# A change to a kernel

A Trainium2 kernel in raw Bass. Each change is traced through the code before it is run; then its result is given, and at the end why.

## The inputs

From the reference program:

~~~python
D_MODEL = 2048
BATCH = 1
SEQ = 256
DEPTH = 2
DEC_BATCH = 8
DEC_SEQ = 4
PAST_LEN = 2048
PAGE_SIZE = 128
N_MIXERS = 2
N_A_LAYERS = (DEPTH + 1) // 2
N_B_LAYERS = DEPTH // 2
A_HEADS = 8
A_DK = D_MODEL // (2 * A_HEADS)
A_DV = D_MODEL // A_HEADS
A_CHUNK = 64
B_EXPAND = 2
B_DINNER = B_EXPAND * D_MODEL
B_HEADDIM = 64
B_HEADS = B_DINNER // B_HEADDIM
B_GROUPS = 8
B_DSTATE = 128
B_DCONV = 4
B_CONV_DIM = B_DINNER + 2 * B_GROUPS * B_DSTATE
B_CHUNK = 128
D_FF = 5632
FFN_CONV = 3
EPS = 1e-6
kernel_name = 'hybrid_mlstm_mamba2_convffn_step'
F32 = jnp.float32
_drawn_inputs = setup_inputs
def setup_inputs(seed: int = 0) -> dict:
    key = jax.random.key(seed)
    ks = iter(jax.random.split(key, 48))
    def nrm(shape, scale):
        return scale * jax.random.normal(next(ks), shape, F32)
    a_cols = 2 * A_HEADS * A_DK + 2 * A_HEADS * A_DV + 2 * A_HEADS
    b_cols = B_DINNER + B_CONV_DIM + B_HEADS
    i_bias = nrm((N_A_LAYERS, A_HEADS), 0.1)
    f_bias = jnp.linspace(3.0, 6.0, A_HEADS, dtype=F32)[None] + nrm((N_A_LAYERS, A_HEADS), 0.1)
    dt0 = jnp.exp(jax.random.uniform(next(ks), (N_B_LAYERS, B_HEADS), F32, math.log(1e-3), math.log(1e-1)))
    b_dt_bias = dt0 + jnp.log(-jnp.expm1(-dt0))
    b_A_log = jnp.log(jax.random.uniform(next(ks), (N_B_LAYERS, B_HEADS), F32, 1.0, 16.0))
    return {
        'x_prompt': nrm((BATCH, SEQ, D_MODEL), 1.0),
        'x_sample': nrm((DEC_BATCH, DEC_SEQ, D_MODEL), 1.0),
        'state_mlstm_C': nrm((N_A_LAYERS, DEC_BATCH, A_HEADS, A_DK, A_DV), 0.3),
        'state_mlstm_n': nrm((N_A_LAYERS, DEC_BATCH, A_HEADS, A_DK), 0.3),
        'state_mlstm_m': nrm((N_A_LAYERS, DEC_BATCH, A_HEADS), 1.0),
        'state_ssm': nrm((N_B_LAYERS, DEC_BATCH, B_HEADS, B_HEADDIM, B_DSTATE), 0.5),
        'state_ssm_conv': nrm((N_B_LAYERS, DEC_BATCH, B_DCONV - 1, B_CONV_DIM), 1.0),
        'state_ffn_conv': nrm((DEPTH, DEC_BATCH, FFN_CONV - 1, 2 * D_FF), 1.0),
        'norm_mix': 1.0 + nrm((DEPTH, D_MODEL), 0.05),
        'norm_ffn': 1.0 + nrm((DEPTH, D_MODEL), 0.05),
        'norm_final': 1.0 + nrm((D_MODEL,), 0.05),
        'a_w_in': nrm((N_A_LAYERS, D_MODEL, a_cols), D_MODEL ** -0.5),
        'a_b_if': jnp.concatenate([i_bias, f_bias], axis=-1),
        'a_w_out': nrm((N_A_LAYERS, A_HEADS * A_DV, D_MODEL), (A_HEADS * A_DV) ** -0.5),
        'b_w_in': nrm((N_B_LAYERS, D_MODEL, b_cols), D_MODEL ** -0.5),
        'b_conv_w': nrm((N_B_LAYERS, B_DCONV, B_CONV_DIM), B_DCONV ** -0.5),
        'b_conv_b': nrm((N_B_LAYERS, B_CONV_DIM), 0.02),
        'b_dt_bias': b_dt_bias,
        'b_A_log': b_A_log,
        'b_D': 1.0 + nrm((N_B_LAYERS, B_HEADS), 0.1),
        'b_norm_w': 1.0 + nrm((N_B_LAYERS, B_DINNER), 0.05),
        'b_w_out': nrm((N_B_LAYERS, B_DINNER, D_MODEL), B_DINNER ** -0.5),
        'f_w_up': nrm((DEPTH, D_MODEL, 2 * D_FF), D_MODEL ** -0.5),
        'f_conv_w': nrm((DEPTH, FFN_CONV, 2 * D_FF), FFN_CONV ** -0.5),
        'f_conv_b': nrm((DEPTH, 2 * D_FF), 0.02),
        'f_w_down': nrm((DEPTH, D_FF, D_MODEL), D_FF ** -0.5),
    }
def setup_inputs(seed=0):
    import zlib
    import numpy as np
    out = dict(_drawn_inputs(seed))
    spreads = {}
    factors = {'f_conv_b': 3.875}
    for name, (base, spread) in spreads.items():
        noise = np.random.default_rng([zlib.crc32(name.encode()), seed]).standard_normal(out[name].shape)
        drawn = base * np.exp(spread * noise) if base else spread * noise
        out[name] = __import__('jax').numpy.asarray(drawn.astype(out[name].dtype))
    for name, factor in factors.items():
        out[name] = (out[name] * factor).astype(out[name].dtype)
    return out
~~~

## The kernel

This version passes the check below. Parts that the changes do not touch are left out, as marked.

~~~python
from contextlib import ExitStack
import numpy as np
import concourse.bass as bass
from concourse import mybir
F32 = mybir.dt.float32
F32R = mybir.dt.float32r
ACT = mybir.ActivationFunctionType
ALU = mybir.AluOpType
P = 128
D_MODEL = 2048
KT = D_MODEL // P
TP, NB, SL = 256, 8, 4
TS = NB * SL
T = TP + TS
A_HEADS, A_DK, A_DV = 8, 128, 256
# ... lines 16 to 18 left out
FT = D_FF // P
FH = FT // 2
# ... lines 21 to 26 stand in the diff
C_AOUT = C_AIN + 6 * A_HEADS
C_F0 = C_AOUT + KT
C_FHALF = 2 * FH + 2 * KT
C_BGATE = C_F0 + 2 * C_FHALF
C_BIN = C_BGATE + 1
C_PART = KT // 2
# ... lines 33 to 37 left out
N_FHALF = 2 * FH + KT
N_BIN = N_F0 + 2 * N_FHALF + 1
# ... lines 40 to 45 left out
ED_BIN = ED_F0 + 2 * KT
ED_F1 = ED_BIN + 4 * KT
def b_place(u, p):
    if not u.terms and u.base in (0, B_GROUPS - 1):
        return 0 if u.base == 0 else 12
    return 4 if p == 1 else 8
class Count:
    def __init__(self, base, *terms):
        self.base, self.terms = base, terms
    def plus(self, n):
        return Count(self.base + n, *self.terms)
    def times(self, n):
        return Count(self.base * n, *[(r, s * n) for r, s in self.terms])
    def add(self, reg, step):
        if isinstance(reg, int):
            return Count(self.base + reg * step, *self.terms)
        return Count(self.base, *self.terms, (reg, step))
    def half(self):
        return Count(self.base // 2, *[(r, s // 2) for r, s in self.terms])
    @property
    def value(self):
        v = self.base
        for r, s in self.terms:
            v = r * s + v
        return v
def wait(eng, sem, count):
    if isinstance(count, int):
        count = Count(count)
    if count.base <= 0:
        return
    eng.wait_ge(sem, count.value)
FIRST_DOWN = ((0, 0), (1, 0), (0, 1), (1, 1), (2, 0), (2, 1), (3, 0), (3, 1))
DOWN = ((0, 0), (0, 1), (1, 0), (1, 1), (2, 0), (2, 1), (3, 0), (3, 1))
class Own:
    def __init__(self, eng, sem):
        self.eng, self.sem, self.n = eng, sem, 0
    def mark(self, ins):
        ins.then_inc(self.sem, 1)
# ... lines 84 to 89 left out
def trunk(nc, d, o):
    with ExitStack() as ctx:
        def sb(name, shape, dt=F32, stack=ctx):
            return stack.enter_context(nc.sbuf_tensor(name, shape, dt))
        def sem(name):
# ... lines 95 to 98 left out
        w_raw = sb("w_raw", [P, 2, CH])
        w_hi = sb("w_hi", [P, 2, CH], F32R)
        w_lo = sb("w_lo", [P, 2, CH], F32R)
# ... lines 102 to 145 left out
        with ExitStack() as st:
            act_hi = sb("act_hi", [P, FH, T], F32R, st)
            act_lo = sb("act_lo", [P, FH, T], F32R, st)
# ... lines 149 to 152 left out
            f_act = sb("f_act", [P, 2, T], F32, st)
# ... lines 154 to 189 left out
        b_cm = b_rows[:, 1, :].rearrange("p (b x) -> p b x", x=TS + SL)
        b_cm_of = [b_rows[:, 1, TS * b:TS * (b + 1)] for b in range(NB)]
        b_ys = b_rows[:, 2, 0:P]
        b_th = work[:, :, :].rearrange("p a t -> p (a t)")[:, 0:BP]
# ... lines 194 to 201 stand in the diff
        act_own, dve_own, pool_own, pool_passed, pe_passed = map(sem, (
            "act_own", "dve_own", "pool_own", "pool_passed", "pe_passed"))
        squared, sq_added, mean_ready, var_ready, root_ready = map(sem, (
            "squared", "sq_added", "mean_ready", "var_ready", "root_ready"))
        hn_hi_ready, hn_lo_ready, rstd_ready = map(sem, (
            "hn_hi_ready", "hn_lo_ready", "rstd_ready"))
        a_n_in, ga_exp, ga_onep, ga_ln, ga_logs, ga_rows, ga_turned, ga_done = map(sem, (
            "a_n_in", "ga_exp", "ga_onep", "ga_ln", "ga_logs", "ga_rows", "ga_turned", "ga_done"))
        a_sel_ready, a_scores, a_kv0, a_dlog, a_dexp, a_kv0_tok, a_probs, a_v1, a_v1_tok, a_vmask = map(sem, (
            "a_sel_ready", "a_scores", "a_kv0", "a_dlog", "a_dexp", "a_kv0_tok", "a_probs", "a_v1", "a_v1_tok",
            "a_vmask"))
        a_num, a_htmp, a_hhi, a_hlo, a_cupd, a_cadd, a_cp_ready = map(sem, (
            "a_num", "a_htmp", "a_hhi", "a_hlo", "a_cupd", "a_cadd", "a_cp_ready"))
        a_c_in, a_c_out = [sem("a_c_in0"), sem("a_c_in1")], [sem("a_c_out0"), sem("a_c_out1")]
        picks_ready = sem("picks_ready")
        a_cp_out, a_nm_out, a_steps, a_otanh, a_klow, a_yraw, a_ysr, ga_high, ga_low = map(sem, (
            "a_cp_out", "a_nm_out", "a_steps", "a_otanh", "a_klow", "a_yraw", "a_ysr", "ga_high", "ga_low"))
        f_old_in, f_prefix, f_tap0, f_tap1, f_conved, f_gated, f_silu, f_prod, f_ahi, f_alo, f_kept, f_new_out = map(sem, (
            "f_old_in", "f_prefix", "f_tap0", "f_tap1", "f_conved", "f_gated", "f_silu", "f_prod", "f_ahi", "f_alo",
            "f_kept", "f_new_out"))
        gb_exp, gb_onep, gb_ln, gb_logs, gb_rows, gb_turned, gb_done, gb_high, gb_low = map(sem, (
            "gb_exp", "gb_onep", "gb_ln", "gb_logs", "gb_rows", "gb_turned", "gb_done", "gb_high", "gb_low"))
        b_old_in, b_prefix, b_tap0, b_taps, b_conved, b_tanh, b_silu, b_kept, b_new_out, b_ztanh, b_zready = map(sem, (
            "b_old_in", "b_prefix", "b_tap0", "b_taps", "b_conved", "b_tanh", "b_silu", "b_kept", "b_new_out",
            "b_ztanh", "b_zready"))
        b_cbx, b_cbx_out, b_xt_out, b_xs, b_xs_out, b_bmask, b_selr, b_rowsr, b_dlog, b_dexp, b_wts, b_xwr = map(sem, (
            "b_cbx", "b_cbx_out", "b_xt_out", "b_xs", "b_xs_out", "b_bmask", "b_selr", "b_rowsr", "b_dlog", "b_dexp",
            "b_wts", "b_xwr"))
        gb_faded, gb_spread, b_cmr, b_yraw, b_ysr, b_gsum = map(sem, (
            "gb_faded", "gb_spread", "b_cmr", "b_yraw", "b_ysr", "b_gsum"))
        b_yst, b_decayed, b_sadd, b_spr, b_yg, b_gsq, b_gms, b_gvar, b_groot, b_gn, b_ghi, b_glo = map(sem, (
            "b_yst", "b_decayed", "b_sadd", "b_spr", "b_yg", "b_gsq", "b_gms", "b_gvar", "b_groot", "b_gn", "b_ghi",
            "b_glo"))
        b_s_in, b_sT_in, b_s_out, b_sp_out, b_steps, b_xhigh, b_xlow, b_blow = map(sem, (
            "b_s_in", "b_sT_in", "b_s_out", "b_sp_out", "b_steps", "b_xhigh", "b_xlow", "b_blow"))
        def packed(ap):
            return ap[:, TP:T].rearrange("p (b l) -> p b l", l=SL)
        def f_samples(ap):
            return ap[:, TP + 2:FP].rearrange("p (b l) -> p b l", l=SL + 2)
# ... lines 241 to 247 left out
        N_CONSTS = 16 * len(CONSTS)
        block = ctx.enter_context(nc.Block())
# ... lines 250 to 256 stand in the diff
            for n in range(4):
                sp.dma_start(x[:, 4 * n:4 * n + 4, :], d["x"][:, 4 * n:4 * n + 4, :]).then_inc(x_in[n], 16)
            load(Count(1), d["wa_in"][0], CH)
            for tile, name in CONSTS:
                sp.dma_start(tile[:], d[name]).then_inc(consts_in, 16)
            sp.dma_start(a_n[:], d["a_n"]).then_inc(a_n_in, 16)
# ... lines 263 to 296 left out
            b_in(Count(7), Count(C_BIN + 86))
            b_out(Count(2), Count(C_BIN + 96))
            b_out(Count(3), Count(C_BIN + 104))
            ffn(C_F1, d["wf_up1"], d["wf_down1"])
# ... lines 301 to 309 stand in the diff
                    end = last and k == len(tiles) - 1
# ... lines 311 to 316 stand in the diff
                return nc.tensor.matmul(out, lhs, rhs, start=start, stop=stop, skip_group_check=True)
            def project(c, taken, bank):
                wait(pe, proj_taken, taken)
                gemm(c, bank, hn_hi, hn_lo, range(KT))
            def norm(k):
                wait(pe, sq_added, KT * (k + 1))
                mm(ps[:, M0, 0:T], mean_mat[:], sumsq[:]).then_inc(mean_ready, 1)
# ... lines 324 to 336 left out
            def a_mix(u, p, j):
                q, k, v0, v1 = (a_io[:, p, n, :] for n in range(4))
                if j == 0:
                    wait(pe, a_sel_ready, u.plus(1))
                    wait(pe, proj_taken, u.times(6).plus(1 + 4))
# ... lines 342 to 410 left out
            def out_chunk(c, n0, m, added, hi, lo, tiles, ready=None, ready_at=None):
                for e in range(2):
                    wait(pe, res_added, added.plus(e - 3))
                    gemm(c, (n0 + 2 * m + e) % 4, hi, lo, tiles, at=8 * e, done=e == 1,
                         each=(lambda k: wait(pe, ready, ready_at[k])) if ready is not None and e == 0 else None)
# ... lines 416 to 425 left out
            out_part(Count(C_AOUT + C_PART), N_AOUT, Count(KT), a_out_hi, a_out_lo, range(8, KT), a_hlo, range(9, KT + 1))
            def ffn(layer, c0, n0, ea0, ed0, k):
                def up_four(h, i, first=False):
                    for j in range(4):
# ... lines 430 to 435 stand in the diff
                            gemm(c, bank, hn_hi, hn_lo, range(KT))
                def down_four(h, i, order):
                    for n, (j, q) in enumerate(order):
                        if q == 0:
                            wait(pe, res_added, Count(ed0 + j - 3).add(h, KT).add(i, 4))
                        elif order is FIRST_DOWN and j == 0:
                            wait(pe, f_alo, Count(layer * FT + FH).add(h, FH))
                        gemm(Count(c0 + 2 * FH + n).add(h, C_FHALF).add(i, 8), (n0 + 2 * FH + j) % 4,
                             act_hi, act_lo, range(q * FH // 2, (q + 1) * FH // 2), q == 0, q == 1)
                def half(h, done):
                    with pe.Fori(0, FH // 2 - done) as i:
                        up_four(h, i if done == 0 else i + done)
                    wait(pe, f_alo, Count(layer * FT + FH // 2).add(h, FH))
# ... lines 449 to 530 left out
            def b_group(u, p, c, mixed):
                for j in range(10):
                    wait(pe, proj_taken, u.times(10).plus(EA_BIN + j - 3))
                    gemm(c.plus(j), (N_BIN + 10 * p + j) % 4, hn_hi, hn_lo, range(KT))
                    if mixed is not None:
# ... lines 536 to 538 left out
                        b_mix(mixed, 1 - p, j)
                    elif j == 9:
                        gate_columns_b()
            b_out = b_out_hi, b_out_lo
# ... lines 543 to 552 stand in the diff
                if j < C_PART:
                    out_chunk(Count(C_BIN + 96 + j), N_BIN, j, Count(ED_BIN + 2 * KT + 2 * j), *b_out, range(4, 12),
# ... lines 555 to 559 left out
            norm(4)
        @block.scalar
# ... lines 562 to 571 stand in the diff
            def input_high(k, t):
                A(hn_hi[:, t, :], x[:, t, :], ACT.Copy, scale=norm_w[:, k, t:t + 1] if isinstance(t, int)
                  else norm_w[:, k, bass.ds(t, 1)]).then_inc(hn_hi_ready, 1)
            def new_tile(buf, t, added, sq, k):
                wait(act, res_added, added)
                wait(act, sq_added, sq.plus(-1))
                A(work[:, buf, :], x[:, t.value, :], ACT.Square).then_inc(squared, 1)
                if k is not None:
                    input_high(k, t.value)
            def down(c0, tiles_done, sq0, last=False, k=None):
                def pair(i, tail):
                    for j in range(2):
# ... lines 584 to 614 stand in the diff
                    act.wait_ge(proj_taken, 1)
                    A(a_rows[0:8, 0, :], a_rows[0:8, 0, :], ACT.Identity, bias=a_small[:, 0:1])
# ... lines 617 to 622 left out
                if j == 4:
# ... lines 624 to 629 left out
                    A(a_two[0:8, 0, T:T + TS], a_rows[0:8, 8, TP:T], ACT.Copy).then_inc(ga_high, 1)
            def gate_columns():
                act.wait_ge(ga_turned, 1)
                cols = ps[:, M1, 0:48].rearrange("p (n b h) -> p n h b", n=2, b=3)
                A(a_acol[:, :, 0:2], cols[:, 0, :, 0:2], ACT.Copy)
                A(a_wcol[:, :, 0:2], cols[:, 1, :, 0:2], ACT.Copy)
                A(a_acol[0:TS, :, 2], cols[0:TS, 0, :, 2], ACT.Copy)
                A(a_wcol[0:TS, :, 2], cols[0:TS, 1, :, 2], ACT.Copy).then_inc(ga_done, 1)
                act.wait_ge(ga_done, 1)
            def a_post(u, p, j):
                if j >= 4:
                    wait(act, proj_taken, u.times(6).plus(1 + j + 1))
                    A(a_io[:, p, j, :], a_io[:, p, j, :], ACT.Tanh, scale=0.5).then_inc(a_otanh, 1)
            def a_mix(u, p, j):
                h = u.value
                if j == 1:
# ... lines 646 to 656 left out
                    A(a_vt[0:TS, 2, 0:P], ps[0:TS, M3, 2 * P:3 * P], ACT.Copy).then_inc(a_kv0_tok, 1)
# ... lines 658 to 667 left out
                if j == 3:
                    for e in range(2):
                        wait(act, a_htmp, u.times(2).plus(e + 1))
                        A(a_out_hi[:, u.times(2).plus(e).value, :], a_h[:, e, :], ACT.Copy).then_inc(a_hhi, 1)
                if j == 4:
                    wait(act, a_cupd, u.times(4).plus(1))
                    wait(act, a_cp_out, u.times(16))
                    A(a_nnew[:, h, 0:1], ps[:, M3, A_DV:A_DV + 1], ACT.Copy)
                    A(a_cp[:], ps[:, M3, 0:A_DV], ACT.Copy).then_inc(a_cp_ready, 1)
            def a_head(u, p, mixed):
# ... lines 678 to 691 stand in the diff
                    a_head(Count(2 + n, (i, 2)), n, Count(1 + n, (i, 2)))
# ... lines 693 to 699 stand in the diff
                def half(h):
                    last = layer == 1 and h == 1
                    def pair(i, par, first_pair=False):
                        m = Count(first // 2 + par).add(h, FH).add(i, 2)
                        for j in range(2):
# ... lines 705 to 711 stand in the diff
                                wait(act, f_conved, m.times(2).plus(1 + 4 * (layer + 1)))
                                wait(act, f_alo, m.plus(-1))
                                gate, th = f_u[:, 2 * par, :], f_act[:, par, :]
                                A(th[:, 0:TP], gate[:, 0:TP], ACT.Tanh)
                                A(packed(th), f_samples(gate)[:, :, 0:SL], ACT.Tanh).then_inc(f_gated, 1)
                            wait(act, proj_taken, n.plus(ea0 + 1))
# ... lines 718 to 725 stand in the diff
                    with act.Fori(0, FH // 2 - (h == 0)) as i:
                        for par in range(2):
                            pair(i + 1 if h == 0 else i, par)
                    down(Count(c0 + 2 * FH).add(h, C_FHALF), Count(ed0).add(h, KT),
                         Count(KT * (k + 1)) if h == 1 else None, last, 2 if layer == 0 and h == 1 else None)
# ... lines 731 to 738 stand in the diff
                    own.link(A(b_rows[0:64, 1, :], b_rows[0:64, 1, :], ACT.Identity, bias=b_small[:, 0:1]))
# ... lines 740 to 745 left out
                if j == 8:
                    act.wait_ge(gb_logs, 1)
                    A(b_nac2[0:64, :], b_rows[0:64, 0, :], ACT.Copy).then_inc(gb_high, 1)
# ... lines 749 to 766 left out
            def b_first_tap(u, p, j):
                wait(act, proj_taken, u.times(10).plus(EA_BIN + j + 1))
# ... lines 769 to 785 left out
            def b_mix(u, p, j):
                if j == 1:
# ... lines 788 to 796 left out
                    A(b_bt[0:TS, 2, :], ps[0:TS, M1, 2 * P:3 * P], ACT.Copy).then_inc(b_cbx_out, 1)
                if j in (2, 4, 6, 8):
# ... lines 799 to 811 left out
                    A(b_x3[TS:2 * TS, :], b_xw[0:TS, 2, :], ACT.Copy).then_inc(b_xhigh, 1)
                if j in (3, 5, 7, 9):
# ... lines 814 to 817 left out
                    A(b_sp[:], ps[:, M3, 0:P], ACT.Copy).then_inc(b_spr, 1)
                    wait(act, b_yg, n.plus(1))
                    A(b_io[:, p, 2 + k, :], b_io[:, p, 6 + k, :], ACT.Square).then_inc(b_gsq, 1)
            def b_group_norm(u, p):
                wait(act, b_gvar, u.plus(1))
                A(b_r[:], b_r[:], ACT.Sqrt).then_inc(b_groot, 1)
                for k in range(4):
                    wait(act, b_gn, u.times(4).plus(k + 1))
# ... lines 826 to 842 stand in the diff
                for n in range(2):
                    b_group(Count(2 + n, (i, 2)), n, Count(C_BIN + 20 + 10 * n, (i, C_BTURN)), Count(1 + n, (i, 2)))
                out_part(Count(C_BIN + 40, (i, C_BTURN)))
            b_group(Count(6), 0, Count(C_BIN + 76), Count(5))
# ... lines 847 to 855 stand in the diff
            norm(4)
        @block.vector
        def _(dve):
# ... lines 859 to 868 stand in the diff
                if between is not None:
                    between()
                wait(dve, root_ready, k + 1)
                V.reciprocal(rstd[:], rstd[:]).then_inc(rstd_ready, 1)
                wait(dve, rstd_ready, k + 1)
            def input_low(k, t):
# ... lines 875 to 877 left out
                STT(hn_lo[:, t, :], x[:, t, :], w, hn_hi[:, t, :].bitcast(F32), ALU.mult, ALU.subtract).then_inc(hn_lo_ready, 1)
            def down(c0, n0, last=False, k=None):
                def four(i, tail, order=DOWN):
                    for n, (j, q) in enumerate(order):
                        ahead = tail and j == 3
                        if q == 1:
                            wait(dve, chunk_done, c0.plus(n + 1).add(i, 8))
# ... lines 885 to 917 stand in the diff
            TS_(gate_taps, gate_taps, 0.5, None, ALU.mult)
# ... lines 919 to 921 left out
            TT(fold[:], fold[:], ident[:, 3 * TS:P], ALU.add)
# ... lines 923 to 929 stand in the diff
                if j == 0:
# ... lines 931 to 943 left out
                if j == 5:
# ... lines 945 to 948 left out
                    TT(a_two[32:40, 0, T:T + TS], row(8)[:, TP:T], high[:, 0, T:T + TS], ALU.subtract).then_inc(ga_low, 1)
                if j == 2:
# ... lines 951 to 960 left out
                    V.tensor_copy(a_mnew[:, 1:], packed(row(7))[:, :, SL - 1]).then_inc(ga_logs, 1)
# ... lines 962 to 965 left out
            def a_mix(u, p, j):
                h = u.value
                q = a_io[:, p, 0, TP:T]
                if j == 1:
# ... lines 970 to 972 left out
                    STT(a_dec[0:TS, TP + P:SC], ps[0:TS, M1, TP:T], a_acol[0:TS, h, 2:3], future[0:TS, TP + P:SC],
                        ALU.subtract, ALU.max).then_inc(a_dlog, 1)
# ... lines 975 to 982 left out
                if j == 2:
                    wait(dve, a_v1_tok, u.plus(1))
                    TT(a_k3[2 * TS:3 * TS, :], a_kw[0:TS, 2, :], a_k3[0:TS, :].bitcast(F32), ALU.subtract)
                    TT(a_v3[TS:2 * TS, :], a_vt[0:TS, 2, :], a_v3[0:TS, :].bitcast(F32), ALU.subtract).then_inc(a_klow, 1)
                    wait(dve, a_otanh, u.times(2).plus(2))
                    a_link(u, 3, TS_(a_io[:, p, 4:6, :], a_io[:, p, 4:6, :], 0.5, 0.5, ALU.mult, ALU.add))
                if j == 3:
# ... lines 990 to 997 left out
                    for e in range(2):
                        n = u.times(2).plus(e)
                        wait(dve, a_hhi, n.plus(1))
                        TT(a_out_lo[:, n.value, :], a_h[:, e, :], a_out_hi[:, n.value, :].bitcast(F32),
                           ALU.subtract).then_inc(a_hlo, 1)
# ... lines 1003 to 1022 left out
            def a_take(u, p, j):
# ... lines 1024 to 1026 left out
                wait(dve, chunk_done, c.plus(1))
                STT(a_io[:, p, j, :], ps[:, c.base % 4, 0:T], A_DK ** -0.5 if j == 1 else 1.0, rstd[:], ALU.mult,
                    ALU.mult).then_inc(proj_taken, 1)
            def a_head(u, p, mixed):
                for j in range(6):
# ... lines 1032 to 1038 stand in the diff
                    a_take(u, p, j)
# ... lines 1040 to 1052 stand in the diff
                    a_head(Count(2 + n, (i, 2)), n, Count(1 + n, (i, 2)))
            for j in range(C_PART):
# ... lines 1055 to 1058 left out
            def ffn(layer, c0, n0, ea0, k):
                first = 2 * FT * layer
# ... lines 1061 to 1069 left out
                for s in range(4):
                    V.memset(f_pad[:, s, 0:2], 0.0).then_inc(f_conved, 1)
                def half(h):
                    last = layer == 1 and h == 1
                    def pair(i, par, first_pair=False):
                        m = Count(first // 2 + par).add(h, FH).add(i, 2)
                        for j in range(2):
                            s = 2 * par + j
                            n = Count(s).add(h, 2 * FH).add(i, 4)
# ... lines 1079 to 1092 stand in the diff
                                STT(prod[:, 0:TP], prod[:, 0:TP], 1.0, g[:, 0:TP], ALU.add, ALU.mult)
                                STT(packed(prod), packed(prod), 1.0, f_samples(g)[:, :, 0:SL], ALU.add,
                                    ALU.mult).then_inc(f_silu, 1)
                            wait(dve, proj_taken, n.plus(ea0 + 1))
                            wait(dve, f_tap0, n.plus(first + 1))
                            w = lambda tap: f_conv[:, layer, n.value, tap:tap + 1]
                            STT(f_u[:, s, 0:FP - 2], f_pad[:, s, 1:FP - 1], w(1), f_u[:, s, 0:FP - 2], ALU.mult,
                                ALU.add).then_inc(f_tap1, 1)
# ... lines 1101 to 1113 stand in the diff
                    with dve.Fori(0, FH // 2 - (h == 0)) as i:
                        for par in range(2):
                            pair(i + 1 if h == 0 else i, par)
                    down(Count(c0 + 2 * FH).add(h, C_FHALF), n0 + 2 * FH, last, 2 if layer == 0 and h == 1 else None)
# ... lines 1118 to 1122 left out
            for s in range(2):
                V.memset(b_pad[:, s, 0:3], 0.0).then_inc(b_conved, 1)
# ... lines 1125 to 1133 stand in the diff
                    dve.wait_ge(gb_exp, 1)
                    TS_(brow(3), brow(2), 1.0, None, ALU.add).then_inc(gb_onep, 1)
# ... lines 1136 to 1146 left out
                if j == 9:
                    dve.wait_ge(gb_high, 1)
                    TT(b_nac2[64:P, :], b_rows[0:64, 0, :], b_nac2[0:64, :].bitcast(F32), ALU.subtract).then_inc(gb_low, 1)
                    dve.wait_ge(gb_faded, 1)
                    TT(b_spread.rearrange("p (h b) -> p h b", b=NB), head_ident[0:64, :].unsqueeze(2).to_broadcast([64, 64, NB]),
                       b_ea4[:, 0, SL - 1:TS:SL].unsqueeze(1).to_broadcast([64, 64, NB]), ALU.mult).then_inc(gb_spread, 1)
                if j == 7:
                    own.link(TS_(b_rows[0:64, 2, 0:TP], b_rows[0:64, 0, 0:TP], -1.0, b_rows[0:64, 0, TP - 1:TP], ALU.mult, ALU.add))
                    end = packed(brow(0))[:, :, SL - 1:SL].to_broadcast([64, NB, SL])
                    TT(packed(brow(2)), end, packed(brow(0)), ALU.subtract).then_inc(gb_logs, 1)
            def b_take(u, p, c, j):
                wait(dve, chunk_done, c.plus(j + 1))
                src = ps[:, (N_BIN + 10 * p + j) % 4, 0:T]
                if j < 6:
                    wait(dve, b_prefix, u.times(6).plus(j + 1))
                    TT(b_pad[:, j % 2, 3:3 + TP], src[:, 0:TP], rstd[:, 0:TP], ALU.mult)
                    TT(b_samples(b_pad[:, j % 2, :])[:, :, 3:], packed(src), packed(rstd), ALU.mult).then_inc(proj_taken, 1)
                else:
                    TT(b_io[:, p, j, :], src, rstd[:], ALU.mult).then_inc(proj_taken, 1)
            def b_post(u, p, j):
                n = u.times(6).plus(j)
                if j < 6:
                    wait(dve, proj_taken, u.times(10).plus(EA_BIN + j + 1))
# ... lines 1170 to 1190 left out
            def b_mix(u, p, j):
                uv = u.value
                if j == 1:
# ... lines 1194 to 1201 left out
                    TT(b_b3[TS:2 * TS, :], b_bt[0:TS, 2, :], b_b3[0:TS, :].bitcast(F32), ALU.subtract).then_inc(b_blow, 1)
# ... lines 1203 to 1218 left out
            def b_weights(u, j):
                if j in (2, 4, 6, 8):
# ... lines 1221 to 1225 left out
                    TT(b_x3[2 * TS:3 * TS, :], b_xw[0:TS, 2, :], b_x3[0:TS, :].bitcast(F32), ALU.subtract).then_inc(b_xlow, 1)
# ... lines 1227 to 1240 left out
            def b_group_norm(u, p):
# ... lines 1242 to 1245 left out
                for k in range(4):
# ... lines 1247 to 1253 left out
                    TT(b_out_lo[:, t, :], work[:, k % 2, :], b_out_hi[:, t, :].bitcast(F32),
                       ALU.subtract).then_inc(b_glo, 1)
            def b_group(u, p, c, mixed):
                for j in range(10):
                    mixes, even = mixed is not None and j < 9, j % 2 == 1
# ... lines 1259 to 1265 stand in the diff
                        b_mix(mixed, 1 - p, 1)
                    if mixes and not even:
                        b_outputs(mixed, 1 - p, j + 1)
# ... lines 1269 to 1279 stand in the diff
                for n in range(2):
                    b_group(Count(2 + n, (i, 2)), n, Count(C_BIN + 20 + 10 * n, (i, C_BTURN)), Count(1 + n, (i, 2)))
                out_part(Count(C_BIN + 40, (i, C_BTURN)), N_BIN)
            b_group(Count(6), 0, Count(C_BIN + 76), Count(5))
            b_group(Count(7), 1, Count(C_BIN + 86), Count(6))
            for j in range(10):
# ... lines 1286 to 1298 stand in the diff
            norm(4)
            for t in range(KT):
                STT(x[:, t, :], x[:, t, :], norm_w[:, 4, t:t + 1], rstd[:], ALU.mult, ALU.mult).then_inc(y_ready, 1)
        @block.gpsimd
        def _(pool):
            G = nc.gpsimd
            own = Own(pool, pool_own)
            def until(sem, count):
                wait(pool, sem, count)
# ... lines 1308 to 1313 left out
            def residual(norms, sq0, used=None, layer=None):
# ... lines 1315 to 1317 left out
                if layer is not None:
                    mixed_out(layer)
                    pool.dma_start(f_old[:], d["f_old"][layer]).then_inc(f_old_in, 16)
# ... lines 1321 to 1341 left out
            def a_mix(u, p, j):
                if j == 0:
                    until(a_v1, u)
                    G.tensor_copy(a_sel[:], a_pick[:, bass.ds(u.value, 1)].to_broadcast([P, P])).then_inc(a_sel_ready, 1)
                if j == 1 and not (u.base == A_HEADS - 1 and not u.terms):
                    nxt = u.plus(1)
                    until(a_c_out[1 - p], nxt.half().times(16))
                    pool.dma_start(a_c[:, 1 - p, :, :], d["a_c"][nxt.value]).then_inc(a_c_in[1 - p], 16)
# ... lines 1350 to 1355 left out
                if j == 5:
                    until(a_cadd, u.plus(1).times(4))
                    pool.dma_start(o["C_s"][u.value], a_c[:, p, :, :]).then_inc(a_c_out[p], 16)
# ... lines 1359 to 1371 left out
            def ffn(layer, k):
                first = 2 * FT * layer
# ... lines 1374 to 1601 left out
~~~

## The check

Each version is built for the chip and then run in the instruction-level simulator with its race detector on. The run must end, and the outputs must be finite and agree with the reference within bounds. A version can fail by a data race, a semaphore race, a deadlock, NaN or inf, wrong values, a read of memory that it has not written, or a refusal by the build. The simulator fills memory that was never written with NaN and refuses most reads of bytes that still belong to an earlier tile.

## Change 1, to the kernel above

~~~diff
--- before.py
+++ after.py
@@ -21,6 +21,7 @@
 EPS = 1e-6
 BIG = 1e30
 CH = 16 * P
+FRONT = CH // 2
 DCH = FH // 2 * P
 SC = TP + P + TS
 C_AIN = 1
@@ -194,8 +195,8 @@
         ps = ctx.enter_context(nc.psum_tensor("ps", [P, 8, 512], F32))
         M0, M1, M2, M3 = 4, 5, 6, 7
         raw_landed = [sem("raw_landed0"), sem("raw_landed1")]
-        w_high, w_low, chunk_done, proj_taken, res_added = map(sem, (
-            "w_high", "w_low", "chunk_done", "proj_taken", "res_added"))
+        w_high, w_low, front_done, chunk_done, proj_taken, res_added = map(sem, (
+            "w_high", "w_low", "front_done", "chunk_done", "proj_taken", "res_added"))
         consts_in, norm_w_in, y_ready, y_stored = map(sem, (
             "consts_in", "norm_w_in", "y_ready", "y_stored"))
         x_in = [sem(f"x_in{n}") for n in range(4)]
@@ -250,7 +251,7 @@
         @block.sync
         def _(sp):
             def load(c, src, cols):
-                wait(sp, w_low, c.plus(-1))
+                wait(sp, w_low, c.plus(-1).times(2))
                 sp.dma_start(w_raw[:, c.base % 2, 0:cols], src).then_inc(raw_landed[c.base % 2], 16)
             sp.dma_start(norm_w[:], d["norm_w"]).then_inc(norm_w_in, 16)
             load(Count(0), d["wa_gate"][0], CH)
@@ -301,9 +302,12 @@
         @block.tensor
         def _(pe):
             def gemm(c, bank, hi, lo, tiles, first=True, last=True, each=None, at=0, done=True):
-                wait(pe, w_low, c.plus(1))
+                if at == 0:
+                    wait(pe, w_low, c.times(2).plus(1))
                 s, out = c.base % 2, ps[:, bank, 0:T]
                 for k, t in enumerate(tiles):
+                    if at + k == FRONT // P:
+                        wait(pe, w_low, c.times(2).plus(2))
                     if each is not None:
                         each(k)
                     col = slice((at + k) * P, (at + k + 1) * P)
@@ -311,6 +315,8 @@
                     nc.tensor.matmul(out, w_hi[:, s, col], hi[:, t, :], start=first and k == 0, stop=False)
                     nc.tensor.matmul(out, w_hi[:, s, col], lo[:, t, :], start=False, stop=False)
                     m = nc.tensor.matmul(out, w_lo[:, s, col], hi[:, t, :], start=False, stop=end)
+                    if at + k == FRONT // P - 1:
+                        m.then_inc(front_done, 1)
                 if done:
                     m.then_inc(chunk_done, 1)
             def mm(out, lhs, rhs, start=True, stop=True):
@@ -430,6 +436,7 @@
                         wait(pe, proj_taken, Count(ea0 + j - 3).add(h, 2 * FH).add(i, 4))
                         c, bank = Count(c0 + j).add(h, C_FHALF).add(i, 4), (n0 + j) % 4
                         if first and j == 0:
+                            wait(pe, res_added, ed0 - 3)
                             first_project(c, bank, k)
                             norm(k)
                         else:
@@ -543,10 +550,12 @@
             b_group(Count(0), 0, Count(C_BIN), None)
             b_group(Count(1), 1, Count(C_BIN + 10), Count(0))
             with pe.Fori(0, 2) as i:
+                wait(pe, res_added, Count(ED_BIN - 3, (i, KT)))
                 for n in range(2):
                     b_group(Count(2 + n, (i, 2)), n, Count(C_BIN + 20 + 10 * n, (i, C_BTURN)), Count(1 + n, (i, 2)))
                 out_part(Count(C_BIN + 40, (i, C_BTURN)), N_BIN, Count(ED_BIN, (i, KT)), *b_out, range(4, 12), b_glo,
                          [Count(4 + k + 1, (i, 8)) for k in range(8)])
+            wait(pe, res_added, ED_BIN + 2 * KT - 3)
             b_group(Count(6), 0, Count(C_BIN + 76), Count(5))
             b_group(Count(7), 1, Count(C_BIN + 86), Count(6))
             for j in range(10):
@@ -562,10 +571,13 @@
         def _(act):
             own = Own(act, act_own)
             A = nc.scalar.activation
-            def split(c, cols=CH):
+            def front(c):
                 wait(act, raw_landed[c.base % 2], c.half().plus(1).times(16))
+                wait(act, front_done, c.plus(-1))
+                A(w_hi[:, c.base % 2, 0:FRONT], w_raw[:, c.base % 2, 0:FRONT], ACT.Copy).then_inc(w_high, 1)
+            def back(c, cols=CH):
                 wait(act, chunk_done, c.plus(-1))
-                A(w_hi[:, c.base % 2, 0:cols], w_raw[:, c.base % 2, 0:cols], ACT.Copy).then_inc(w_high, 1)
+                A(w_hi[:, c.base % 2, FRONT:cols], w_raw[:, c.base % 2, FRONT:cols], ACT.Copy).then_inc(w_high, 1)
             def norm(k):
                 wait(act, var_ready, k + 1)
                 A(rstd[:], rstd[:], ACT.Sqrt).then_inc(root_ready, 1)
@@ -584,31 +596,38 @@
                         for q in range(2):
                             ahead = tail and j == 1
                             if not (ahead and last):
-                                split(c0.plus(j * 2 + q + 2).add(i, 4), CH if ahead else DCH)
-                        if sq0 is not None:
-                            new_tile(j, Count(j).add(i, 2), tiles_done.plus(j + 1).add(i, 2), sq0.plus(j).add(i, 2), k)
+                                back(c0.plus(j * 2 + q + 2).add(i, 4), CH if ahead else DCH)
+                            if q == 1 and sq0 is not None:
+                                new_tile(j, Count(j).add(i, 2), tiles_done.plus(j + 1).add(i, 2), sq0.plus(j).add(i, 2), k)
+                            if not (last and tail and 2 * j + q > 0):
+                                front(c0.plus(j * 2 + q + 3).add(i, 4))
                 with act.Fori(0, KT // 2 - 1) as i:
                     pair(i, False)
                 pair(KT // 2 - 1, True)
             def out_part(c, added=None, sq=None, k=None):
                 with act.Fori(0, C_PART // 2) as i:
                     for m in range(2):
-                        split(c.plus(m + 2).add(i, 2))
+                        back(c.plus(m + 2).add(i, 2))
                         for e in range(2):
                             if k is not None:
                                 t = Count(2 * m + e, (i, 4))
                                 new_tile(e, t, t.plus(added + 1), t.plus(sq), k)
-            split(Count(0))
+                        front(c.plus(m + 3).add(i, 2))
+            front(Count(0))
+            back(Count(0))
             act.wait_ge(norm_w_in, 16)
             for t in range(KT):
                 act.wait_ge(x_in[t // 4], 16)
                 input_high(0, t)
-            split(Count(1))
+            front(Count(1))
+            back(Count(1))
             for t in range(KT):
                 wait(act, sq_added, t - 1)
                 A(work[:, t % 2, :], x[:, t, :], ACT.Square).then_inc(squared, 1)
                 if t == KT // 2:
-                    split(Count(2))
+                    front(Count(2))
+                    back(Count(2))
+            front(Count(3))
             act.wait_ge(consts_in, N_CONSTS)
             def gates(j):
                 if j == 0:
@@ -678,14 +697,16 @@
                 for j in range(6):
                     if mixed is not None:
                         a_mix(mixed, 1 - p, j)
-                    split(u.times(6).plus(C_AIN + j + 2))
+                    back(u.times(6).plus(C_AIN + j + 2))
                     if mixed is None:
                         if j == 0:
                             norm(0)
                         gates(j)
                     a_post(u, p, j)
+                    if mixed is None and j == 5:
+                        gate_columns()
+                    front(u.times(6).plus(C_AIN + j + 3))
             a_head(Count(0), 0, None)
-            gate_columns()
             a_head(Count(1), 1, Count(0))
             with act.Fori(0, 3) as i:
                 for n in range(2):
@@ -693,7 +714,8 @@
             for j in range(C_PART):
                 if j < 6:
                     a_mix(Count(7), 1, j)
-                split(Count(C_AOUT + j + 2))
+                back(Count(C_AOUT + j + 2))
+                front(Count(C_AOUT + j + 3))
             out_part(Count(C_AOUT + C_PART), KT, KT, 1)
             def ffn(layer, c0, ea0, ed0, k):
                 first = 2 * FT * layer
@@ -705,7 +727,7 @@
                             s = 2 * par + j
                             n = Count(s).add(h, 2 * FH).add(i, 4)
                             c = Count(c0 + s).add(h, C_FHALF).add(i, 4)
-                            split(c.plus(2))
+                            back(c.plus(2))
                             if first_pair and j == 0:
                                 norm(k)
                             if j == 1:
@@ -718,8 +740,10 @@
                             w = lambda tap: f_conv[:, layer, n.value, tap:tap + 1]
                             A(f_u[:, s, 0:FP - 2], f_pad[:, s, 0:FP - 2], ACT.Identity, bias=w(3),
                               scale=w(0)).then_inc(f_tap0, 1)
-                        wait(act, f_prod, m.plus(1))
-                        A(act_hi[:, Count(par).add(i, 2).value, :], f_act[:, par, :], ACT.Copy).then_inc(f_ahi, 1)
+                            if j == 1:
+                                wait(act, f_prod, m.plus(1))
+                                A(act_hi[:, Count(par).add(i, 2).value, :], f_act[:, par, :], ACT.Copy).then_inc(f_ahi, 1)
+                            front(c.plus(3))
                     if h == 0:
                         pair(0, 0, True)
                         pair(0, 1)
@@ -731,8 +755,9 @@
                 half(0)
                 half(1)
             ffn(0, C_F0, EA_F0, ED_F0, 1)
-            split(Count(C_BGATE + 2))
+            back(Count(C_BGATE + 2))
             norm(2)
+            front(Count(C_BGATE + 3))
             def gates_b(j):
                 if j == 5:
                     wait(act, proj_taken, EA_BGATE + 1)
@@ -826,17 +851,20 @@
                     A(b_out_hi[:, b_place(u, p) + k, :], work[:, k % 2, :], ACT.Copy).then_inc(b_ghi, 1)
             def b_group(u, p, c, mixed):
                 for j in range(10):
-                    split(c.plus(j + 2))
+                    back(c.plus(j + 2))
                     b_first_tap(u, p, j)
                     if mixed is not None and j < 9:
                         b_mix(mixed, 1 - p, j + 1)
                     b_tanh_of(u, j)
                     if mixed is None:
                         gates_b(j)
+                    if j < 9:
+                        front(c.plus(j + 3))
                 if mixed is None:
                     gate_columns_b()
                 else:
                     b_group_norm(mixed, 1 - p)
+                front(c.plus(9 + 3))
             b_group(Count(0), 0, Count(C_BIN), None)
             b_group(Count(1), 1, Count(C_BIN + 10), Count(0))
             with act.Fori(0, 2) as i:
@@ -847,9 +875,11 @@
             b_group(Count(7), 1, Count(C_BIN + 86), Count(6))
             for j in range(10):
                 if j < C_PART:
-                    split(Count(C_BIN + 96 + j + 2))
+                    back(Count(C_BIN + 96 + j + 2))
                 if j < 9:
                     b_mix(Count(7), 1, j + 1)
+                if j < C_PART:
+                    front(Count(C_BIN + 96 + j + 3))
             b_group_norm(Count(7), 1)
             out_part(Count(C_BIN + 104), ED_BIN + 3 * KT, 3 * KT, 3)
             ffn(1, C_F1, EA_F1, ED_F1, 3)
@@ -859,10 +889,15 @@
             own = Own(dve, dve_own)
             V = nc.vector
             STT, TT, TS_ = V.scalar_tensor_tensor, V.tensor_tensor, V.tensor_scalar
-            def split(c, cols=CH):
-                wait(dve, w_high, c.plus(1))
+            def low_part(c, cols):
                 s = c.base % 2
-                TT(w_lo[:, s, 0:cols], w_raw[:, s, 0:cols], w_hi[:, s, 0:cols].bitcast(F32), ALU.subtract).then_inc(w_low, 1)
+                TT(w_lo[:, s, cols], w_raw[:, s, cols], w_hi[:, s, cols].bitcast(F32), ALU.subtract).then_inc(w_low, 1)
+            def front(c):
+                wait(dve, w_high, c.times(2).plus(1))
+                low_part(c, slice(0, FRONT))
+            def back(c, cols=CH):
+                wait(dve, w_high, c.times(2).plus(2))
+                low_part(c, slice(FRONT, cols))
             def norm(k, between=None):
                 wait(dve, mean_ready, k + 1)
                 TS_(rstd[:], ps[:, M0, 0:T], EPS, None, ALU.add).then_inc(var_ready, 1)
@@ -885,33 +920,39 @@
                             t = Count(j).add(i, 4).value
                             TT(x[:, t, :], x[:, t, :], ps[:, (n0 + j) % 4, 0:T], ALU.add).then_inc(res_added, 1)
                         if not (ahead and last):
-                            split(c0.plus(n + 2).add(i, 8), CH if ahead else DCH)
+                            back(c0.plus(n + 2).add(i, 8), CH if ahead else DCH)
                         if q == 1 and k is not None:
                             input_low(k, Count(j).add(i, 4))
+                        if not (last and tail and n >= 5):
+                            front(c0.plus(n + 3).add(i, 8))
                 four(0, False, FIRST_DOWN)
                 with dve.Fori(0, KT // 4 - 2) as i:
                     four(i + 1, False)
                 four(KT // 4 - 1, True)
-            def out_chunk(c, n0, m, t, k=None, then=None):
+            def out_chunk(c, n0, m, t, k=None, then=None, ahead=True):
                 wait(dve, chunk_done, c.plus(1))
                 for e in range(2):
                     xt = x[:, t.plus(e).value, :]
                     TT(xt, xt, ps[:, (n0 + 2 * m + e) % 4, 0:T], ALU.add).then_inc(res_added, 1)
                 if then is not None:
                     then()
-                split(c.plus(2))
+                back(c.plus(2))
                 for e in range(2):
                     if k is not None:
                         input_low(k, t.plus(e))
+                if ahead:
+                    front(c.plus(3))
             def out_part(c, n0, k=None):
                 with dve.Fori(0, C_PART // 2) as i:
                     for m in range(2):
                         out_chunk(c.plus(m).add(i, 2), n0, m, Count(2 * m, (i, 4)), k)
-            split(Count(0))
+            front(Count(0))
+            back(Count(0))
             dve.wait_ge(norm_w_in, 16)
             for t in range(KT):
                 input_low(0, Count(t))
-            split(Count(1))
+            front(Count(1))
+            back(Count(1))
             dve.wait_ge(consts_in, N_CONSTS)
             TS_(b_conv[:], b_conv[:], 0.5, None, ALU.mult)
             gate_taps = f_conv[:].rearrange("p l (t two) k -> p l t two k", two=2)[:, :, :, 0, :]
@@ -923,7 +964,9 @@
             TT(a_pick[:], ident[:, 0:8], ident[:, TS:TS + 8], ALU.add).then_inc(picks_ready, 1)
             V.memset(a_dec[:], 0.0)
             V.memset(a_two[:].bitcast(F32), 0.0).then_inc(ga_high, 1)
-            split(Count(2))
+            front(Count(2))
+            back(Count(2))
+            front(Count(3))
             row = lambda n: a_rows[0:8, n, :]
             m0 = a_small[:, 2:2 + NB]
             def gates(j):
@@ -1032,7 +1075,7 @@
                     if mixed is not None:
                         a_mix(mixed, 1 - p, j)
                     if mixed is None and j == 0:
-                        split(Count(C_AIN + 2))
+                        back(Count(C_AIN + 2))
                         norm(0)
                         TT(a_rows[0:8, 0, :], ps[0:8, 0, 0:T], rstd[0:8, :], ALU.mult)
                         TT(a_rows[0:8, 1, :], ps[32:40, 0, 0:T], rstd[32:40, :], ALU.mult).then_inc(proj_taken, 1)
@@ -1040,13 +1083,16 @@
                     if mixed is not None and j == 2:
                         a_evict(mixed)
                     if not (mixed is None and j == 0):
-                        split(u.times(6).plus(C_AIN + j + 2))
+                        back(u.times(6).plus(C_AIN + j + 2))
                     if mixed is None:
                         gates(j)
+                    if not (mixed is None and j == 5):
+                        front(u.times(6).plus(C_AIN + j + 3))
             a_head(Count(0), 0, None)
             dve.wait_ge(ga_done, 1)
             dve.wait_ge(a_n_in, 16)
             own.link(V.memset(a_rows[:, 0, :], 0.0))
+            front(Count(C_AIN + 8))
             a_head(Count(1), 1, Count(0))
             with dve.Fori(0, 3) as i:
                 for n in range(2):
@@ -1079,14 +1125,14 @@
                             c = Count(c0 + s).add(h, C_FHALF).add(i, 4)
                             ahead = first_pair and j == 0
                             if ahead:
-                                norm(k, lambda: split(c.plus(2)))
+                                norm(k, lambda: back(c.plus(2)))
                             wait(dve, chunk_done, c.plus(1))
                             wait(dve, f_prefix, n.plus(first + 1))
                             src = ps[:, (c0 + s) % 4, 0:T]
                             TT(f_pad[:, s, 2:2 + TP], src[:, 0:TP], rstd[:, 0:TP], ALU.mult)
                             TT(f_samples(f_pad[:, s, :])[:, :, 2:], packed(src), packed(rstd), ALU.mult).then_inc(proj_taken, 1)
                             if not ahead:
-                                split(c.plus(2))
+                                back(c.plus(2))
                             g, v, prod = f_u[:, 2 * par, :], f_u[:, 2 * par + 1, :], f_act[:, par, :]
                             if j == 1:
                                 wait(dve, f_gated, m.plus(1))
@@ -1101,13 +1147,15 @@
                             wait(dve, f_tap1, n.plus(first + 1))
                             STT(f_u[:, s, 0:FP - 2], f_pad[:, s, 2:FP], w(2), f_u[:, s, 0:FP - 2], ALU.mult,
                                 ALU.add).then_inc(f_conved, 1)
-                        wait(dve, f_silu, m.plus(1))
-                        wait(dve, f_conved, m.times(2).plus(2 + 4 * (layer + 1)))
-                        TT(prod[:, 0:TP], prod[:, 0:TP], v[:, 0:TP], ALU.mult)
-                        TT(packed(prod), packed(prod), f_samples(v)[:, :, 0:SL], ALU.mult).then_inc(f_prod, 1)
-                        wait(dve, f_ahi, m.plus(1))
-                        t = Count(par).add(i, 2).value
-                        TT(act_lo[:, t, :], f_act[:, par, :], act_hi[:, t, :].bitcast(F32), ALU.subtract).then_inc(f_alo, 1)
+                            if j == 1:
+                                wait(dve, f_silu, m.plus(1))
+                                wait(dve, f_conved, m.times(2).plus(2 + 4 * (layer + 1)))
+                                TT(prod[:, 0:TP], prod[:, 0:TP], v[:, 0:TP], ALU.mult)
+                                TT(packed(prod), packed(prod), f_samples(v)[:, :, 0:SL], ALU.mult).then_inc(f_prod, 1)
+                                wait(dve, f_ahi, m.plus(1))
+                                t = Count(par).add(i, 2).value
+                                TT(act_lo[:, t, :], f_act[:, par, :], act_hi[:, t, :].bitcast(F32), ALU.subtract).then_inc(f_alo, 1)
+                            front(c.plus(3))
                     if h == 0:
                         pair(0, 0, True)
                         pair(0, 1)
@@ -1125,9 +1173,10 @@
             V.memset(b_cb[:], 0.0)
             V.memset(b_dec[:], 0.0)
             V.memset(b_xdt[:, 2, :], 0.0)
-            split(Count(C_BGATE + 2))
+            back(Count(C_BGATE + 2))
             norm(2)
             TT(b_rows[0:64, 1, :], ps[0:64, (N_BIN - 1) % 4, 0:T], rstd[0:64, :], ALU.mult).then_inc(proj_taken, 1)
+            front(Count(C_BGATE + 3))
             brow = lambda n: b_rows[0:64, n, :] if n < 3 else b_tmp[:, n - 3, :]
             def gates_b(j):
                 if j == 5:
@@ -1259,7 +1308,7 @@
                     b_take(u, p, c, j)
                     if mixes and even:
                         b_mix(mixed, 1 - p, j + 1)
-                    split(c.plus(j + 2))
+                    back(c.plus(j + 2))
                     if mixes and even:
                         b_weights(mixed, j + 1)
                     if mixes and j == 0:
@@ -1269,11 +1318,14 @@
                     b_post(u, p, j)
                     if mixed is None:
                         gates_b(j)
+                    if j < 9:
+                        front(c.plus(j + 3))
                 if mixed is None:
                     dve.wait_ge(gb_done, 1)
                     own.link(V.memset(b_rows[:, 1, :], 0.0))
                 else:
                     b_group_norm(mixed, 1 - p)
+                front(c.plus(9 + 3))
             b_group(Count(0), 0, Count(C_BIN), None)
             b_group(Count(1), 1, Count(C_BIN + 10), Count(0))
             with dve.Fori(0, 2) as i:
@@ -1286,13 +1338,15 @@
                 if j % 2 == 1 and j < 9:
                     b_mix(Count(7), 1, j + 1)
                 if j < C_PART:
-                    out_chunk(Count(C_BIN + 96 + j), N_BIN, j, Count(2 * j))
+                    out_chunk(Count(C_BIN + 96 + j), N_BIN, j, Count(2 * j), ahead=False)
                 if j % 2 == 1 and j < 9:
                     b_weights(Count(7), j + 1)
                 if j == 0:
                     b_mix(Count(7), 1, 1)
                 if j % 2 == 0:
                     b_outputs(Count(7), 1, j + 1)
+                if j < C_PART:
+                    front(Count(C_BIN + 96 + j + 3))
             b_group_norm(Count(7), 1)
             out_part(Count(C_BIN + 104), N_BIN, 3)
             ffn(1, C_F1, N_F1, EA_F1, 3)
~~~

### Trace

1. The hunks in order.
- `FRONT = CH // 2` = 1024 columns, 8 tiles.
- New semaphore `front_done`.
- `load` waits `w_low` at twice the old count.
- `gemm` waits `w_low` 2c+1 at `at == 0` and 2c+2 at tile 8, and increments `front_done` at tile 7.
- PE gets three kinds of added `res_added` waits: in `up_four` (`ed0 - 3`), before each looped b group pair (`ED_BIN - 3`), and before group 6 (`ED_BIN + 2 * KT - 3`).
- ACT: `split` becomes `front`/`back` on `w_hi`, `w_high` counts two per chunk. `down`, `out_part`, the start, `a_head`, `ffn`, the b gates, `b_group` and the tail put `back(c+2)` then `front(c+3)`. In `down`, `new_tile` moves inside the q loop.
- DVE: the same split on `w_lo` and `w_low`, with `front(c+3)` in `down`, `out_chunk`, `a_head`, `pair`, `b_group` and the tail.

2. Does `load` still protect `w_raw`? Chunk c overwrites the slot of c-2. The wait is 2(c-1). Chunks 0..c-2 contribute exactly 2(c-1) increments, all from DVE in alternating order. For c = 3 that is 4, so both parts of chunks 0 and 1 are done. `w_low, c.plus(-1).times(2)` closes this.

3. Does `front_done` fire once per chunk? A projection gemm has 16 tiles with at = 0, so it fires at k = 7. A down chunk has FH // 2 = 11 tiles, so k = 7 exists. An output chunk is two gemms of 8 tiles: at = 0 reaches 7, and at = 8 starts at 8. One increment each. `first_project` is among the omitted lines, so whether it goes through `gemm` is not visible.

4. Is `w_hi` overwritten too early? `front(c)` waits for `front_done` c-1, so the front matmuls of 0..c-2 have completed. `back(c)` waits `chunk_done` c-1. DVE writes `w_lo` only after the matching `w_high`, hence after both. The DCH case writes columns 1024 to 1407 in `back`, a nonempty slice that stays legal for the engines.

5. PSUM banks. `w_low` for `front(c)` now follows only the eviction of chunk c-3, where previously it followed c-2. Projection to projection reuses a bank four chunks later, so c-4 is covered. After an output part, the first new output reuses the bank of the first output of chunk c-2, which `front(c)` no longer covers. `wait(pe, res_added, ed0 - 3)` and the two b waits cover it. The next output reuses the second output of c-2 relative to the first new chunk, which is its own c-3, covered. Projection to output chunks: the second output chunk's e = 1 reuses the bank of its own c-2. Its gemm starts at tile 8, where the 2c+2 wait follows `back(c)` and so the eviction of c-2. No bank conflict found.

6. End of the program. ACT, last half, tail i = 7: chunks 28..31 relative. `back` runs for 30 and 31, and `front(31)` runs at 2j+q = 0, then no more. DVE, tail i = 3: n = 4 gives `front(31)`, n = 5 gives `back(31)`, and n >= 5 gives no front. Both sides agree and no nonexistent chunk is awaited.

7. Does anything between the new `front` calls on ACT wait for DVE work that lies behind the same `front` on DVE? The candidate is `down`, because ACT steps by pairs while DVE's first four tiles use `FIRST_DOWN = ((0, 0), (1, 0), (0, 1), (1, 1), ...)`. Take h = 1 of layer 0, where `sq0` is not None. Call its down start D (c0 + 2FH + C_FHALF). `tiles_done` is ED_F0 + KT.

ACT, pair i = 0:
- j = 0, q = 0: `back(D+2)`, then `front(D+3)`.
- j = 0, q = 1: `back(D+3)`, then `new_tile(0, ...)`, whose first line is `wait(act, res_added, added)` with added = tiles_done + 1.
- Only after that, `front(D+4)`.

DVE, `four(0, False, FIRST_DOWN)`:
- n = 0, (0,0): q = 0, no eviction, `back(D+2)`, `front(D+3)`.
- n = 1, (1,0): q = 0, no eviction, `back(D+3)`, then `front(D+4)`, which begins `wait(dve, w_high, c.times(2).plus(1))`, i.e. 2(D+4)+1.
- n = 2, (0,1): q = 1, the first `res_added` increment of this half.

8. Could `res_added` already stand at tiles_done + 1? The count before this half is ED_F0 + KT: PE's `Count(ed0 + j - 3).add(h, KT)` uses the same base for bank reuse, four outputs back. The printed `res_added` increments are DVE's in `down` and `out_chunk`. The tile-0 add of this half sits at n = 2, behind n = 1's `front(D+4)` in DVE's own stream. So the value is tiles_done, one short.

9. Could `w_high` reach 2(D+4)+1 otherwise? Its increments come only from ACT's `front` and `back`. After `back(D+3)` it stands at 2(D+3)+2 = 2(D+4). The next increment is `front(D+4)`, behind `new_tile`. VectorE and ScalarE queues are strict FIFO by the Trainium skill's TensorE page, and each wait stands ahead in its own stream, so neither side can pass its wait. ACT waits for DVE's add and DVE waits for ACT's `front(D+4)`: a cycle of two, on every schedule.

10. Why the old form escaped it: at n = 1 DVE needed only `split(D+3)`, which ACT issued before `new_tile(0)`. DVE then reached n = 2, added tile 0, and ACT went on to `split(D+4)`. The new `front(c+3)` at n = 1 reaches one chunk further than ACT had come.

11. Is h = 0 safe? There `sq0` is None, so no `new_tile`, and both engines simply run back/front pairs. Later pairs in plain `DOWN` order add tile 0 at n = 1 before `front`, so ACT's `new_tile` is satisfied in time. Only the first four tiles of h = 1 fail.

12. Elsewhere, `out_part` on ACT does `back(c+m+2)`, `new_tile` for both e, then `front(c+3)`. DVE adds both tiles before `back(c+2)` and `front(c+3)`, so this is consistent. In `pair`, ACT's j = 1 waits `f_prod` before `front`, and DVE produces `f_prod` before its own `front` and waits `f_ahi`, which ACT gives before `front`. That order also holds. The omitted a_mix and b_mix parts cannot be checked fully.

13. Weighing: memory and bank orders hold in the printed lines. The cycle in the down part of layer 0's second half is certain, needs no timing, and is met before any output is complete. The forecast is a hang, with DVE at `w_high` 2(D+4)+1 and ACT at `res_added` ED_F0 + KT + 1.

Verdict before the run: it deadlocks (chance of passing: 3 in 100).

### Result

The version deadlocked.

~~~text
DeadlockException: Deadlock detected!
simulate(): machine quiescent with 52 timeline(s) still parked — deadlock:
  core 0 I-13007: parked on SemWait { wait: SyncWait { sync_type: semaphore, id: 107, ant_name: Some("res_added"), wait_mode: sem_ge_reg, wait_value: None, wait_reg: Some("Activation_tmp_13003") }, receive_overhead_ns: 4 }
  core 0 I-16919: parked on SemWait { wait: SyncWait { sync_type: semaphore, id: 102, ant_name: Some("w_high"), wait_mode: sem_ge_imm, wait_value: Some(379), wait_reg: None }, receive_overhead_ns: 7 }
  core 0 I-21220: parked on SemWait { wait: SyncWait { sync_type: semaphore, id: 121, ant_name: Some("squared"), wait_mode: sem_ge_reg, wait_value: None, wait_reg: Some("Pool_tmp_21217") }, receive_overhead_ns: 8 }
[cut]
~~~

## Trying a fix

Steps 7 to 9 found it: `w_high` 379 is 2(D+4)+1 with D = 185, VectorE's `front(D+4)` at n = 1, and the Activation wait on `res_added` is `new_tile(0)`. A repair must put tile 0's add ahead of that front on VectorE.

~~~diff
--- before.py
+++ after.py
@@ -920,9 +920,11 @@
                             t = Count(j).add(i, 4).value
                             TT(x[:, t, :], x[:, t, :], ps[:, (n0 + j) % 4, 0:T], ALU.add).then_inc(res_added, 1)
+                        if order is FIRST_DOWN and n == 2:
+                            front(c0.plus(4).add(i, 8))
                         if not (ahead and last):
                             back(c0.plus(n + 2).add(i, 8), CH if ahead else DCH)
                         if q == 1 and k is not None:
                             input_low(k, Count(j).add(i, 4))
-                        if not (last and tail and n >= 5):
+                        if not (last and tail and n >= 5 or order is FIRST_DOWN and n == 1):
                             front(c0.plus(n + 3).add(i, 8))
                 four(0, False, FIRST_DOWN)
~~~

Tile 0's add needs only chunk D+2, whose low parts are finished at n = 0, so `new_tile(0)` is released and ScalarE reaches `front(D+4)`. VectorE then runs `front(D+4)`, `back(D+4)` and `front(D+5)` in order, so `w_low` keeps its total and alternation. Chunk D+4 merely starts its low part later. The remaining risk is a second cycle or race in left-out lines of the mixers, which the run had not reached. Chance of passing: 80 in 100.

The patched version deadlocked.

~~~text
DeadlockException: Deadlock detected!
simulate(): machine quiescent with 16 timeline(s) still parked — deadlock:
  Core 0: ACT waits for PE, PE waits for DVE, DVE waits for ACT.
  The program has branches, so an instruction said to be still to come may never run.
  Core 0: ACT is stuck at I-14645 (Activation, kernel.py:577): front_done (Sem104) is 322 and must be >= 323. PE I-9859 (Matmult, kernel.py:317) would add 1, but comes 30 instructions after I-9812, where PE is stuck; 45 more instructions would add to it.
  Core 0: PE is stuck at I-9812 (Matmult, kernel.py:323): b_yg (Sem222) is 31 and must be >= 32. DVE I-19797 (TensorTensor, kernel.py:1286) would add 1, but comes 3 instructions after I-19792, where DVE is stuck.
[cut]
~~~

### A second try, on top of the first

The first fault is gone: the run has passed both feed-forward halves of layer 0, and a second cycle that it hid now shows in the group 7 tail. ScalarE's `front_done` 323 belongs to `front(324)`, with 324 = C_BIN + 106, issued at j = 7. That count needs the front of chunk 322 = C_BIN + 104, which PE issues only after group 7's mixing, where it waits `b_yg` 32. VectorE gives that in `b_outputs(Count(7), 1, 9)` at j = 8, behind its own `front(324)`, most likely its stuck wait. The added `front(Count(C_BIN + 96 + j + 3))` at j = 7 set it off on both engines. Chunk 322 likely also reads group 7's normalised output, so that front belongs after `b_group_norm`, as in `b_group`.

~~~diff
--- before.py
+++ after.py
@@ -879,7 +879,8 @@
                 if j < 9:
                     b_mix(Count(7), 1, j + 1)
-                if j < C_PART:
+                if j < C_PART - 1:
                     front(Count(C_BIN + 96 + j + 3))
             b_group_norm(Count(7), 1)
+            front(Count(C_BIN + 106))
             out_part(Count(C_BIN + 104), ED_BIN + 3 * KT, 3 * KT, 3)
             ffn(1, C_F1, EA_F1, ED_F1, 3)
@@ -1348,7 +1349,8 @@
                 if j % 2 == 0:
                     b_outputs(Count(7), 1, j + 1)
-                if j < C_PART:
+                if j < C_PART - 1:
                     front(Count(C_BIN + 96 + j + 3))
             b_group_norm(Count(7), 1)
+            front(Count(C_BIN + 106))
             out_part(Count(C_BIN + 104), N_BIN, 3)
             ffn(1, C_F1, N_F1, EA_F1, 3)
~~~

ScalarE and VectorE now finish group 7's mixing and norm before asking for chunk 322's front, so PE can reach it. Each engine still issues `front(324)` once, between `back(323)` and `back(324)`, so `w_high` and `w_low` keep their totals and order. Chunk 322 itself needs neither part of 324. Layer 1's halves repeat the pattern that already ran in layer 0, with the first repair applied. What remains is a race or a wait in left-out lines near the end. Chance of passing: 85 in 100.

The patched version passed the check.

The run confirms both repairs together. The first alone took the run past the first cycle and into the second; the second was not tested alone, and nothing ran on a chip. The patch cures both cycles. It defers `front(D+4)` on VectorE in all four halves, though h = 0 has no `new_tile`. "A repair must" is too strong: `new_tile(0)` behind ScalarE's front also breaks the cycle. Of the mixers "which the run had not reached", the mLSTM mixer was behind it. What chunk 322 reads and where `b_yg` rises were guesses at left-out lines.

## Why change 1 failed

The rule comes from the code: each engine issues its own waits in order, and two or more waits that each need what follows another one never end. A part issued one chunk further ahead may wait only for work that does not lie behind it.

In the tail the old `split(C_BIN + 105)` at j = 7 needed only chunk C_BIN + 103, which PE issues ahead of group 7's last mixing. Neither cycle needs particular timing, so a chip would hang too.

The trace in hindsight. The forecast was right. Steps 7 to 9 decided it.

Step 13 is false in "before any output is complete": `pool.dma_start(o["C_s"][u.value], ...)` stores mLSTM states before the layer 0 FFN.

Step 11 is too narrow in "Only the first four tiles of h = 1 fail" if read for the whole kernel: the run of the first try locked in the group 7 tail as well, and step 12 passes over that place. The patched version has neither cycle.

Step 3 left `first_project` open; the patched version ran to the end, so `front_done` reached every count waited for. Step 12 left the omitted a_mix and b_mix lines unchecked, as it says, and the second cycle ran through the mixing of group 7.

To carry over. When work for a later chunk is moved ahead on two engines that visit tiles in different orders, write both streams out for the first trips and check that no wait on one stands before the increment the other needs while itself needing what the other issues only after its own wait. Do the same at a tail where mixing and a norm still stand before the chunk whose progress the early issue waits for.
